# A change to a kernel

A Trainium2 kernel in raw Bass. Each change is traced through the code before it is run; then its result is given, and at the end why.

## The inputs

From the reference program:

~~~python
D_MODEL = 1024
BATCH = 1
SEQ = 512
DEPTH = 1
DEC_BATCH = 8
DEC_SEQ = 1
PAST_LEN = 1024
PAGE_SIZE = 128
HEAD_DIM = 64
POOL_WINDOWS = (2, 4, 8, 16)
POOL_WIDTH = D_MODEL // 4
POOL_GROUP = POOL_WIDTH // len(POOL_WINDOWS)
POOL_STATE = max(POOL_WINDOWS) - 1
NSA_WIDTH = D_MODEL // 2
NSA_HEADS = NSA_WIDTH // HEAD_DIM
NSA_KV_HEADS = 2
NSA_REP = NSA_HEADS // NSA_KV_HEADS
N_BRANCH = 3
CMP_BLOCK = 32
CMP_STRIDE = 16
CMP_HIDDEN = 2 * HEAD_DIM
SEL_BLOCK = 64
SEL_TOPK = 16
CMP_PER_SEL = SEL_BLOCK // CMP_STRIDE
WINDOW = 512
FORCE_BONUS = 1000.0
MEM_LEN = 256
MEM_WIDTH = D_MODEL - POOL_WIDTH - NSA_WIDTH
MEM_HEADS = 4
MEM_HEAD_DIM = MEM_WIDTH // MEM_HEADS
ROPE_DIM = HEAD_DIM // 4
ROPE_THETA = 500000.0
N_EXPERT_GROUPS = 4
EXPERTS_PER_GROUP = 8
TOP_K_INNER = 2
EXPERT_FF = 512
Q_BLOCK = 128
N_KV_SLOTS = 4
NSA_KV_WIDTH = N_BRANCH * 2 * NSA_KV_HEADS * HEAD_DIM
GATE_WIDTH = NSA_HEADS * N_BRANCH
EPS = 1e-6
~~~

The reference program's inputs, by name, type and shape:

~~~text
x_prompt: float32 [1, 512, 1024]
x_sample: float32 [8, 1, 1024]
cache_kv: float32 [1, 80, 128, 4, 2, 64]
cache_win: float32 [1, 8, 512, 2, 2, 64]
state_pool: float32 [1, 8, 15, 256]
cache_mem_kv: float32 [1, 8, 256, 2, 4, 64]
page_table: int32 [8, 8]
mem_prompt: float32 [1, 256, 1024]
g_attn: float32 [1, 1024]
w_in: float32 [1, 1024, 1816]
g_q: float32 [1, 64]
g_k: float32 [1, 3, 64]
pe_cmp: float32 [1, 2, 32, 64]
w_cmp1: float32 [1, 2, 2048, 128]
w_cmp2: float32 [1, 2, 128, 64]
w_pool: float32 [1, 4, 64, 64]
s_pool: float32 [1, 256]
g_mem: float32 [1, 1024]
w_mem_kv: float32 [1, 1024, 512]
g_mq: float32 [1, 64]
g_mk: float32 [1, 64]
g_mix: float32 [1, 1024]
w_out: float32 [1, 1024, 1024]
g_ffn: float32 [1, 1024]
w_router1: float32 [1, 1024, 4]
b_router1: float32 [1, 4]
w_router2: float32 [1, 1024, 4, 8]
b_router2: float32 [1, 4, 8]
w_gate: float32 [1, 4, 8, 1024, 512]
w_up: float32 [1, 4, 8, 1024, 512]
w_down: float32 [1, 4, 8, 512, 1024]
~~~

## The kernel

This version passes the check below. Parts that the changes do not touch are left out, as marked.

~~~python
from contextlib import ExitStack
import concourse.bass as bass
from concourse import mybir
F32 = mybir.dt.float32
BF16 = mybir.dt.bfloat16
I32 = mybir.dt.int32
U32 = mybir.dt.uint32
ALU = mybir.AluOpType
ACT = mybir.ActivationFunctionType
AX = mybir.AxisListType
P = 128
D = 1024
KD = D // P
T = 512
# ... lines 15 to 17 left out
HD = 64
R, G = 4, 2
H = R * G
# ... lines 21 to 27 left out
TILES = T // P
# ... lines 29 to 32 left out
N_ITEMS = 2 + TILES + 1
ORDER = [0, 1, NB] + list(range(2, NB))
HALVES = [(s, hf) for s in ORDER for hf in range(2 if s < NB else 1)]
KP = ORDER.index(NB)
U0, Q0, K0, M0, V0, G0 = 0, 256, 768, 1152, 1408, 1792
ZW = 1816
ZC = ZW // 4
NG = (V0 - Q0) // HD
FRONT = 2 * ZW + 2 * KD * P + 3 * (V0 - Q0) + HD * MH + 4 * N_ITEMS + 4 * D
NEXP = 32
FF = 512
KF = FF // P
# ... lines 45 to 75 left out
TURN = [3, 2, 1, 0]
# ... lines 77 to 83 left out
def constants():
# ... lines 85 to 100 left out
    for w, win in enumerate(WINDOWS):
# ... lines 102 to 104 left out
        before = ((tout + P - tin < win) & (tout + P - tin > 0)) / np.float32(win)
        first = ((tin <= tout) & (tout - tin < win)) / np.minimum(tout + 1, win).astype(np.float32) - eye
        for j, m in enumerate((own, before, first)):
# ... lines 108 to 142 left out
class Kernel:
# ... lines 144 to 161 left out
    def c(self, at, n, rows=P):
# ... lines 163 to 169 left out
    def project(self):
        nc, I, O = self.nc, self.ins, self.outs
        st = ExitStack()
        first, sample = 2, 3
        n_items = N_ITEMS
        rows = [P, P, P, NB] + [P] * (TILES - 1)
        tile_of = [None, None, 0, TILES] + list(range(1, TILES))
        slot = [0, 1, 0, None, 1, 0, 1]
        early_heads = (3 * ZC - Q0) // HD
        early = self.w_b[:, 0:6 * ZW].rearrange("p (k n) -> p k n", n=ZW)
        late, xT, junk, g_head, stat, scratch, xbuf = self.front_parts(
            (2 * ZW, 2 * KD * P, 2 * (V0 - Q0), V0 - Q0 + HD * MH, n_items * 4, D, 3 * D))
# ... lines 182 to 185 left out
        w_in = [early[:, k, :] for k in range(6)] + [late[:, k, :] for k in range(KD - 6)]
# ... lines 187 to 190 left out
        at = 6 * ZW + D + n_items * NG + 2 * KD
        xTs = self.w_b[:, at:at + KD * NB].rearrange("p (k n) -> p k n", k=KD)
        gstat = self.w_b[:, 6 * ZW + D:6 * ZW + D + n_items * NG].rearrange("p (t n) -> p t n", n=NG)
        g_cols = self.w_b[:, 6 * ZW + D + n_items * NG:6 * ZW + D + n_items * NG + 2 * KD].rearrange("p (j k) -> p j k", j=2)
        S = lambda n: self.sem(n, st)
# ... lines 196 to 201 left out
        ms_ready, rms_ready, sq_ready, gms_ready, grms_ready, z_done, stored = (S(n) for n in (
            "ms_ready", "rms_ready", "sq_ready", "gms_ready", "grms_ready", "z_done", "stored"))
# ... lines 204 to 206 left out
        self.norm_done, self.turned_x, self.z_made, self.z_kept, self.heads_done, self.stored = ms_ready, xT_in_psum, z_in_psum, z_ready, z_done, stored
        memz = self.raw[:, 0, 0, :, :]
        xs = [I["mem"][j * P:(j + 1) * P, :] for j in range(2)] + [I["x"][t * P:t * P + ROWS[t], :] for t in tile_of[first:]]
        def zt(t):
            return memz[:, t, :] if t < first else z[:, tile_of[t], :]
        def turned_rows(t):
            return xTs if t == sample else xT[:, slot[t], :, :]
        def groups(t):
            return (0, MH) if t < first else (Q0, NG)
        chunks = [1, 1] + [4] * (TILES + 1)
        self.z_chunks = sum(chunks)
        self.heads_all = N_ITEMS + 1
        done = lambda t: sum(chunks[:t])
        def in_psum(t, a):
            if t < first:
                return pz[:, t, :]
            return self.ps[32 * a:32 * a + NB, 6 + a // 2, 0:ZC] if t == sample else pz[:, a, 0:ZC]
        def sync(sp):
# ... lines 225 to 231 left out
            for j in range(4):
                sp.dma_start(early[:, 2 * j:2 * j + 2, :] if j < 3 else late[:, :, :], I["w_in"].rearrange("(p k) n -> p k n", k=KD)[:, 2 * j:2 * j + 2, :]).then_inc(win_in[j], 16)
# ... lines 234 to 257 left out
            for n in range(first, n_items):
# ... lines 259 to 265 left out
                dst = kv[at:at + r, :].rearrange("p (b s c) -> p b s c", b=2, s=2)
                sp.dma_start(dst[:, :, 0, :], k3(t, r)[:, 0:2, :]).then_inc(kv_stored, 16)
                sp.wait_ge(z_ready, done(n + 1))
                sp.dma_start(dst[:, :, 1, :], v3(t, r)[:, 0:2, :]).then_inc(kv_stored, 16)
# ... lines 270 to 272 left out
                else:
                    dst = O["win_s"].rearrange("(b n) c -> b n c", b=NB)[:, T - 1, :]
                    sp.dma_start(dst[:, 0:128], k3(t, r)[:, 2, :]).then_inc(stored, 16)
                    sp.dma_start(dst[:, 128:256], v3(t, r)[:, 2, :]).then_inc(stored, 16)
# ... lines 277 to 279 left out
        def gpsimd(pool):
            pool.wait_ge(win_in[3], 16)
            src = I["cache_win"].rearrange("(b n) c -> b (n c)", b=NB)
            dst = O["win_s"].rearrange("(b n) c -> b (n c)", b=NB)
            w = (T - 1) * 256
            pool.dma_start(dst[:, 0:w].rearrange("b (a n) -> b a n", a=7), src[:, 256:256 + w].rearrange("b (a n) -> b a n", a=7)).then_inc(self.moved, 16)
            src = I["state_pool"].rearrange("(b n) c -> b (n c)", b=NB)
            dst = O["pool_s"].rearrange("(b n) c -> b (n c)", b=NB)
            pool.dma_start(dst[:, 0:(STATE - 1) * 256], src[:, 256:STATE * 256]).then_inc(self.moved, 16)
        def vector(dve):
# ... lines 290 to 298 left out
            def take_x(t):
# ... lines 300 to 305 left out
                nc.vector.tensor_tensor(turned_rows(t)[:, :, 0:r], pt[:, :, 0:r], g_cols[:, 1 if t < first else 0, :].unsqueeze(2).broadcast_to([P, KD, r]),
                                        ALU.mult).then_inc(xT_ready, 1)
            def heads(t, lo, hi, part):
# ... lines 309 to 312 left out
                gs = gstat[0:r, t, lo:hi]
# ... lines 314 to 317 left out
                nc.vector.tensor_scalar(gs, gs, 1.0 / HD, EPS, ALU.mult, ALU.add).then_inc(gms_ready, 1)
                dve.wait_ge(grms_ready, part + 1)
                ch.then(nc.vector.reciprocal(gs, gs))
                ch.then(nc.vector.tensor_tensor(b3, b3, gs.unsqueeze(2).broadcast_to([r, n, HD]), ALU.mult))
                last = nc.vector.tensor_tensor(buf, buf, g_head[0:r, V0 - Q0:V0 - Q0 + w] if t < first else g_head[0:r, lo * HD:hi * HD], ALU.mult)
                if t < first or lo > 0:
# ... lines 324 to 330 left out
                if t == first:
# ... lines 332 to 341 left out
            for t in range(n_items):
                if t + 1 < n_items:
                    take_x(t + 1)
                if t + 2 < n_items:
                    norm(t + 2)
                if t < n_items - 1:
                    heads(t, 0, groups(t)[1], t)
            heads(n_items - 1, 0, early_heads, n_items - 1)
            heads(n_items - 1, early_heads, NG, n_items)
        def scalar(act):
            act.dma_start(g_cols[:, :, :], I["g_rows"].rearrange("j (p k) -> p j k", k=KD)).then_inc(gains_in, 16)
            def root(t):
                act.wait_ge(ms_ready, t + 1)
                nc.scalar.activation(stat[0:rows[t], t, 2:3], stat[0:rows[t], t, 1:2], ACT.Sqrt).then_inc(rms_ready, 1)
            def keep(t, a):
                act.wait_ge(z_in_psum, done(t) + a + 1)
                dst = memz[:, t, :] if t < first else zt(t)[0:rows[t], a * ZC:(a + 1) * ZC]
                if t != sample:
                    nc.scalar.activation(dst, in_psum(t, a), ACT.Copy, scale=stat[0:rows[t], t, 3:4]).then_inc(z_ready, 1)
                else:
                    nc.scalar.copy(dst, in_psum(t, a)).then_inc(z_ready, 1)
# ... lines 363 to 367 left out
            def roots(t, lo, hi, part):
                act.wait_ge(gms_ready, part + 1)
                nc.scalar.activation(gstat[0:rows[t], t, lo:hi], gstat[0:rows[t], t, lo:hi], ACT.Sqrt).then_inc(grms_ready, 1)
            root(0)
            root(1)
            for t in range(n_items - 1):
# ... lines 374 to 379 left out
                if t + 2 < n_items:
                    root(t + 2)
                roots(t, 0, n, t)
                if t + 2 == sample:
                    act.wait_ge(rstd_ready, sample + 1)
                    x = xin[sample][0:NB, :]
                    nc.scalar.activation(x, x, ACT.Copy, scale=stat[0:NB, sample, 3:4]).then_inc(row_scaled, 1)
            t = n_items - 1
            act.wait_ge(rstd_ready, n_items)
            act.wait_ge(xT_in_psum, n_items)
            for b in range(2):
                self.load_new_keys(act, b)
            for a in range(3):
                keep(t, a)
            act.wait_ge(z_ready, done(t) + 3)
            squares(t, 0, early_heads, t)
            roots(t, 0, early_heads, t)
# ... lines 397 to 403 stand in the diff
                if t != sample:
                    pe.wait_ge(x_in[t], 16)
                else:
                    pe.wait_ge(row_scaled, 1)
                if t >= 1:
                    pe.wait_ge(xT_ready, t)
                for k in range(KD):
                    ins = nc.tensor.transpose(pt[:, k, 0:r], x[0:r, k:D:KD], self.c(C_ID, r, r))
                ins.then_inc(xT_in_psum, 1)
            def bank_free(t, a):
                if t == first and a < 2:
                    pe.wait_ge(z_ready, a + 1)
                if t > sample:
                    pe.wait_ge(z_ready, done(first if t == sample + 1 else t - 1) + a + 1)
            def product(t, a, k):
                r = rows[t]
                rhs = w_in[k][:, a * ZC:(a + 1) * ZC] if t >= first else w_mem[:, k, :]
# ... lines 421 to 425 left out
            for t in range(n_items):
                if first < t < n_items - 1:
                    turn(t + 1)
                pe.wait_ge(xT_ready, t + 1)
                if t < first:
# ... lines 431 to 436 left out
                elif t == first or t == sample:
                    for a in range(4):
                        bank_free(t, a)
                    for k in range(KD):
                        if t == first and k % 2 == 0:
                            pe.wait_ge(win_in[k // 2], 16)
                        for a in range(4):
                            product(t, a, k)
                        if t == first and k == 5:
                            turn(t + 1)
                else:
                    for a in range(chunks[t]):
                        bank_free(t, a)
# ... lines 450 to 456 stand in the diff
        if s == NB:
            for c in range(2):
                sp.dma_start(dst[:, c, :, 0:256], self.outs["kv_p"][256 * c:256 * c + 256, 0:256].rearrange("(p t) c -> p t c", t=2)).then_inc(self.kv_in[i % 4], 16)
            return
        src = self.ins["cache_kv"].rearrange("(g p t) c -> g p (t c)", p=64, t=2)
        for pg in range(4):
            at = sp.value_load(self.pages[0:1, bass.ds(s * NB + 4 * hf + pg, 1)], min_val=0, max_val=src.shape[0] - 1)
            half = slice(64 * (pg % 2), 64 * (pg % 2) + 64)
            sp.dma_start(dst[half, pg // 2, :, :].rearrange("p t c -> p (t c)"),
                         src[bass.ds(at, 1), :, :].rearrange("g p c -> (g p) c")).then_inc(self.kv_in[i % 4], 16)
    def load_new_keys(self, act, b):
        srcw = self.ins["cache_win"].rearrange("(b p j) c -> b p j c", b=NB, j=4)
        srcm = self.ins["cache_mem"].rearrange("(b p j) c -> b p j c", b=NB, j=2)
        act.dma_start(self.winK[:, b % 2, :, :], srcw[b, :, :, 0:128]).then_inc(self.wk_in[b % 2], 16)
# ... lines 471 to 477 stand in the diff
        raw, w1 = self.raw, self.w1
        kvc = self.xg.rearrange("p u (c a t d) -> p u c a t d", c=2, a=4, t=2)
        NG3 = 3 * G * NC_S
        xk, KsT, KwT, KmT, gxk, _, xv, gxv, _, Q, Qm, w2, w2pad, imp, scb, sst, kTn, gat, g64, hbias, zb, _, winK, memK = self.front_parts(
            (3072, 1024, 512, 512, NG3, 182, 3072, NG3, 290, NB * 72, 2 * NB * 36, 128, 256, 96, 64, 16, 16, 24, 3, 2, 256, 35, 1024, 1024))
        XT = [a.rearrange("p (s g r m) -> p s g r m", s=3, g=G, r=8) for a in (xk, xv)]
        gx = [gxk, gxv]
        gt = self.os_buf[:, 0:2 * NG3].rearrange("p (q n) -> p q n", q=2)
        KmT = KmT.rearrange("p (a n) -> p a n", a=2)
        winK = self.winK = winK.rearrange("p (u j c) -> p u j c", u=2, j=4)
        memK = self.memK = memK.rearrange("p (u j c) -> p u j c", u=2, j=2)
# ... lines 489 to 493 left out
        zb = zb[0:1, :].bitcast(BF16)
# ... lines 495 to 497 left out
        v_in, w_in_, zeroed, steps_d, vs_ready, xt_cleared, pe_ready = (S(n) for n in (
            "v_in", "cmp_w_in", "zeroed", "stream_dve", "vs_ready", "xt_cleared", "pe_ready"))
        small_in_psum, q_ready, turned, out_a, out_d, sorted_ = (S(n) for n in (
            "small_in_psum", "q_ready", "turned", "out_a", "out_d", "sorted"))
# ... lines 502 to 504 left out
        om_in_psum, om_ready = S("om_in_psum"), S("om_ready")
        scored, cs_in_psum, ec, pc, imp_in_psum, es, ps_ready, pT_in_psum, pT_ready, o_in_psum, oT_ready, os_in_psum = (S(n) for n in (
            "scored", "cs_in_psum", "ec", "pc", "imp_in_psum", "es", "ps_ready", "pT_in_psum", "pT_ready", "o_in_psum", "oT_ready", "os_in_psum"))
        win_taken, sel_taken = S("win_taken"), S("sel_taken")
        ps, z = self.ps, self.z
        win0, misc, hid, cmp_ = ps[:, 2, :], ps[:, 3, :], ps[:, 6, :], ps[:, 7, :]
        kcT, vc = self.kcT, self.vc
        smp = TILES
        units = {s: 8 if s < NB else 2 for s in ORDER}
        first = {s: sum(units[r] for r in ORDER[:j]) for j, s in enumerate(ORDER)}
        NUNIT = sum(units.values())
        half_of = {h: i for i, h in enumerate(HALVES)}
# ... lines 517 to 523 stand in the diff
            return first[s] + (2 if s == NB else 5 + hf)
        def half_free(eng, i):
            eng.wait_ge(sorted_, i + 1)
            eng.wait_ge(vs_ready, sum(s < NB for s, _ in HALVES[:i + 1]))
            eng.wait_ge(turned, after_half(i))
        late = self.w_a[:, 2048:6144]
        Vm = [self.w_a[:, at:at + 2048].rearrange("p (b j d) -> p b j d", b=4, j=2) for at in (6144, 0)]
        ssb, swb, smb = late[0:64, 0:1040], late[0:64, 1040:1568], late[0:32, 2400:2656]
        pTw = late[:, 1568:1824].rearrange("p (a b) -> p a b", a=4)
        pTm = late[:, 1824:1888].rearrange("p (a b) -> p a b", a=2)
        pTs = late[:, 1888:2400].rearrange("p (a b) -> p a b", a=8)
        dgn = late[0:64, 2656:2784].rearrange("p (a b) -> p a b", a=2)
        nw = late[0:NB, 2784:2912].rearrange("p (a b) -> p a b", a=2)
        oa, om = late[:, 2912:3168], late[:, 3168:3680]
        pTc = late[0:64, 3680:3744]
        zb2 = late[0:1, 3744:4000].bitcast(BF16)
        tops = late[0:64, 4000:4017]
        marks = {}
# ... lines 542 to 556 stand in the diff
                    at = (2 * G) * NC_S + NC_P + 1
                    ch.then(nc.vector.tensor_copy(hbias[:, q:q + 1], ps[:, 6 + q, at:at + 1]))
                x, t = gx[q], gt[:, q, :]
                ch.then(nc.vector.tensor_scalar(x, ps[:, 6 + q, 0:NG3], hbias[:, q:q + 1], None, ALU.add))
                ch.then(nc.vector.tensor_tensor(t, x, x, ALU.mult))
                ch.then(nc.vector.tensor_scalar(t, t, 0.044715, 1.0, ALU.mult, ALU.add))
                nc.vector.tensor_tensor(t, t, x, ALU.mult).then_inc(hx_ready, 1)
                dve.wait_ge(he_ready, 2 * j + q + 1)
                nc.vector.scalar_tensor_tensor(x, t, 1.0, x, ALU.add, ALU.mult).then_inc(gel_ready, 1)
            def keep_k(j):
                dve.wait_ge(kc_in_psum, j + 1)
                nc.vector.tensor_copy(kcT[:, 3 * j:3 * j + 3, 0:NC_S], ps[:, 6, 0:3 * NC_S].rearrange("p (s n) -> p s n", s=3)).then_inc(kc_ready, 1)
# ... lines 569 to 571 left out
            dve.wait_ge(self.heads_done, self.heads_all)
            out(0)
            dve.wait_ge(zeroed, 6)
# ... lines 575 to 581 left out
            for g in range(G):
# ... lines 583 to 593 left out
            def peak(j, rows, src, mark):
                ch.then(nc.vector.tensor_reduce(sst[0:rows, j, 0:1], src, AX.X, ALU.max))
# ... lines 596 to 605 left out
            for s in ORDER[1:3]:
                out(s)
            for j in range(2):
                a, b, c = ORDER[3 * j + 3:3 * j + 6]
# ... lines 610 to 666 left out
        def sync(sp):
            sp.wait_ge(self.turned_x, N_ITEMS)
            sp.wait_ge(self.norm_done, N_ITEMS)
# ... lines 670 to 684 left out
        def gpsimd(pool):
# ... lines 686 to 699 left out
            pool.wait_ge(self.turned_x, N_ITEMS)
            pool.wait_ge(self.norm_done, N_ITEMS)
            nc.gpsimd.memset(zb, 0.0).then_inc(zeroed, 1)
            nc.gpsimd.memset(Q, 0.0).then_inc(zeroed, 1)
            nc.gpsimd.memset(Qm[:, :, :], 0.0).then_inc(zeroed, 1)
            nc.gpsimd.memset(w2pad[:, :, :], 0.0).then_inc(zeroed, 1)
            nc.gpsimd.memset(scb[:, :], 0.0).then_inc(zeroed, 1)
            nc.gpsimd.memset(imp[:, :, :], 0.0).then_inc(zeroed, 1)
            def sort(i):
                s, hf = HALVES[i]
                self.half_in(pool, i)
                r, h = HALVES[i - 2]
                pool.wait_ge(turned, first[r] + 2 * h + 2)
                take_kv(i)
                take_vs(i)
# ... lines 715 to 720 stand in the diff
            pool.wait_ge(xt_cleared, 2)
# ... lines 722 to 731 stand in the diff
                for b in range(NB):
                    pool.dma_start(g64[H * b:H * b + H, :], self.gate_dram[b].rearrange("(q c) -> c q", q=3)).then_inc(gate_in, 16)
            for i in range(6, len(HALVES)):
                sort(i)
            pool.wait_ge(turned, NUNIT)
# ... lines 737 to 751 stand in the diff
            def tanh(j, q):
                act.wait_ge(hx_ready, 2 * j + q + 1)
                nc.scalar.activation(gt[:, q, :], gt[:, q, :], ACT.Tanh, scale=0.7978845608028654).then_inc(he_ready, 1)
            out(0)
            act.wait_ge(gclamp, 1)
            nc.scalar.activation(gat[:, :], gat[:, :], ACT.Exp, scale=-1.0).then_inc(gexp, 1)
            for s in ORDER[1:3]:
                out(s)
            for j in range(2):
                a, b, c = ORDER[3 * j + 3:3 * j + 6]
                tanh(j, 0)
# ... lines 763 to 768 left out
            for g in range(2):
                nc.scalar.copy(swb[32 * g:32 * g + 32, 1:512], ps[64:96, g, 1:512]).then_inc(win_taken, 1)
# ... lines 771 to 773 left out
            for g in range(2):
                for hf in range(2):
                    nc.scalar.copy(ssb[32 * g:32 * g + 32, 512 * hf:512 * hf + 512], ps[32 * hf:32 * hf + 32, g, :]).then_inc(sel_taken, 1)
# ... lines 777 to 786 left out
            nc.scalar.copy(late[:, 1568:1824], ps[:, 5, 0:256])
            nc.scalar.copy(pTc[0:NC_S, :], ps[0:NC_S, 5, 256:320])
            nc.scalar.copy(late[:, 1824:1888], ps[:, 5, 448:512])
            nc.scalar.copy(nw[:, 1, :], ps[0:NB, 5, 384:448]).then_inc(pT_ready, 1)
            act.wait_ge(pT_in_psum, 2)
            nc.scalar.copy(late[:, 1888:2400], ps[:, 4, :])
            nc.scalar.copy(nw[:, 0, :], hid[0:NB, 256:320]).then_inc(pT_ready, 1)
            tanh(2, 1)
            act.wait_ge(om_in_psum, 4)
            nc.scalar.copy(om, ps[:, 0, :]).then_inc(om_ready, 1)
            act.wait_ge(os_in_psum, 1)
            nc.scalar.copy(self.o_s[:, 512:768], ps[0:NB, 5, 0:256])
        def tensor(pe):
# ... lines 800 to 807 stand in the diff
                    pe.wait_ge(sorted_, i + 1)
                    for c in range(4):
                        src = kvc[:, i % 2, c % 2, 2 * (u % 2) + c // 2, :, :].rearrange("p t d -> p (t d)")
                        ins = nc.tensor.transpose(dst[:, 128 * c:128 * c + 128], src, ident(P))
                elif u < 6:
                    i = half_of[s, u - 4]
                    for c in range(4):
                        ins = nc.tensor.transpose(dst[:, 128 * c:128 * c + 128], raw[:, i % 4, c // 2, c % 2, 256:384], ident(P))
                elif u == 6:
                    pe.wait_ge(wk_in[s % 2], 16 * (s // 2 + 1))
                    for c in range(4):
                        ins = nc.tensor.transpose(dst[:, 128 * c:128 * c + 128], winK[:, s % 2, c, :], ident(P))
                else:
                    pe.wait_ge(mk_in[s % 2], 16 * (s // 2 + 1))
                    for c in range(4):
                        ins = nc.tensor.transpose(dst[:, 128 * c:128 * c + 128], memK[:, s % 2, c % 2, 128 * (c // 2):128 * (c // 2) + 128], ident(P))
                ins.then_inc(turned, 1)
            def small():
                for r in range(R):
                    nc.tensor.transpose(cmp_[:, 8 * r:8 * r + 8], z[0:NB, smp, Q0 + 128 * r:Q0 + 128 * r + 128], ident(NB))
                for j in range(2):
                    nc.tensor.transpose(cmp_[:, 32 + 8 * j:40 + 8 * j], z[0:NB, smp, M0 + 128 * j:M0 + 128 * j + 128], ident(NB))
                for j in range(2):
                    ins = nc.tensor.transpose(cmp_[:, 48 + 8 * j:56 + 8 * j], z[0:NB, smp, K0 + 128 * (j + 1):K0 + 128 * (j + 2)], ident(NB))
                ins.then_inc(small_in_psum, 1)
            def compress(j, q, taps):
# ... lines 834 to 841 stand in the diff
                        pe.wait_ge(q_ready, 1)
                    else:
                        pe.wait_ge(kc_ready if q == 0 else vc_ready, j)
                for l in taps:
                    ins = nc.tensor.matmul(ps[:, 6 + q, 0:NG3], w1[:, q, l, :],
                                           XT[q][:, :, :, l % 8, l // 8:l // 8 + NC_S].rearrange("p s g m -> p (s g) m"), start=(l == 0), stop=(l == 15))
                if l == 15:
                    ins.then_inc(hid_in_psum, 1)
            add = dict(start=False, stop=False, skip_group_check=True)
            def score(s, part):
                g = s // 4
                q = Q[:, 64 * s + 32 * g:64 * s + 32 * g + 32]
# ... lines 854 to 861 stand in the diff
                    for a in range(2):
                        nc.tensor.matmul(ps[96:128, 0, 0:MEM], Qm[:, a, 32 * s:32 * s + 32], KmT[:, a, :], **add)
                elif part == 3:
                    for a in range(2):
                        ins = nc.tensor.matmul(misc[32 * g:32 * g + 32, 64 + a:65 + a], q, kTn[:, a, s:s + 1], **add)
                    ins.then_inc(scored, 1)
            def blocks_k(j):
                pe.wait_ge(gel_ready, 2 * j + 1)
                gk = gx[0].rearrange("p (s g n) -> p g s n", s=3, g=G)
                for g in range(G):
                    ins = nc.tensor.matmul(ps[:, 6, 0:3 * NC_S], w2pad[:, g, :], gk[:, g, :, :], start=(g == 0), stop=(g == 1))
                ins.then_inc(kc_in_psum, 1)
            def blocks_v(j):
                pe.wait_ge(gel_ready, 2 * j + 2)
# ... lines 876 to 898 stand in the diff
                if j in (4, 7):
                    blocks_k(j // 3 - 1)
                    blocks_v(j // 3 - 1)
            compress(2, 0, range(16))
            score(NB - 1, 1)
            score(NB - 1, 3)
            compress(2, 1, range(4))
            blocks_k(2)
            compress(2, 1, range(4, 6))
            pe.wait_ge(kc_ready, 3)
            for i in range(4):
                for g in range(2):
# ... lines 911 to 925 left out
            pe.wait_ge(zeroed, 7)
            nc.tensor.matmul(win0, zb2[0:1, 0:128], zb2[0:1, :], start=True, stop=False, skip_group_check=True)
            pe.wait_ge(sel_taken, 4)
            nc.tensor.matmul(ps[:, 0, :], zb2[0:1, 0:128], zb2[0:1, :], start=True, stop=False, skip_group_check=True)
# ... lines 930 to 963 left out
                    ins.then_inc(o_in_psum, 1)
            for n, (src, bank, wide) in ((1, (om, 5, 256)), (0, (oa, 4, 128))):
                if n == 1:
                    pe.wait_ge(om_ready, 1)
                else:
                    pe.wait_ge(oT_ready, 1)
                for c in range(H if n == 0 else MH):
                    for u in range(2):
                        v = src[:, wide * u + (64 * (c % 2) if n == 0 else 64 * c):][:, 0:64]
                        ins = nc.tensor.matmul(ps[0:NB, bank, 64 * c:64 * c + 64], self.c(C_SEL + NB * (8 * u + c), NB), v, start=(u == 0), stop=(u == 1))
            ins.then_inc(os_in_psum, 1)
# ... lines 975 to 981 stand in the diff
            project[2](dve)
            stream[2](dve)
        @block.sync
        def _(sp):
            project[0](sp)
            stream[0](sp)
        @block.gpsimd
        def _(pool):
            project[1](pool)
            stream[1](pool)
        @block.scalar
        def _(act):
            project[3](act)
            stream[3](act)
        @block.tensor
        def _(pe):
            project[4](pe)
            stream[4](pe)
# ... lines 1000 to 1021 left out
    def kept(self):
        keep, NT = self.spare[:, HALF:], TILES + 1
        one, total, rank, pw, row = (keep[:, sum(KEEP[:j]):sum(KEEP[:j + 1])] for j in range(5))
        return one.rearrange("p (t k e) -> p t k e", t=NT, k=2), total, rank, pw.rearrange("p (t k) -> p t k", t=NT), row
    def load_mix(self, sp):
        I = self.ins
        sp.dma_start(self.w_pool, I["w_pool"].rearrange("(a p) d -> p a d", a=2)).then_inc(self.mix_consts_in, 16)
        sp.dma_start(self.state[0:NB * STATE, :], I["state_pool"]).then_inc(self.mix_consts_in, 16)
        with self.nc.allow_non_contiguous_dma("1280 gains"):
            for a, n, src in ((KD, 2, 2 * D), (0, KD, 0)):
                sp.dma_start(self.cols[:, a:a + n], I["mix_rows"][src:src + n * P].rearrange("(k p) -> p k", p=P)).then_inc(self.cols_in, 16)
# ... lines 1033 to 1038 left out
    def attend(self):
        nc, I, O = self.nc, self.ins, self.outs
        st = ExitStack()
        S = lambda n: self.sem(n, st)
        ps, z = self.ps, self.z
# ... lines 1044 to 1057 left out
        (mz_in, gclamp, gexp, steps, turned, out_a, out_d) = (S(n) for n in (
# ... lines 1059 to 1076 left out
        units = [(t, kind, rs) for t in TURN
                 for kind, rs in [("cmp", range(R))] + [("sel", range(r, r + fit[t])) for r in range(0, R, fit[t])]
                 + [("mem", range(R))] + [("win", range(r, r + fit[t])) for r in range(0, R, fit[t])]]
        NU = len(units)
        values = [(t, kind, k) for t in TURN for kind in ("cmp", "sel", "mem", "win") for k in range(t + 1 if kind in ("sel", "win") else 1)]
        NV = len(values)
        need = [max(u for u in range(NU) if units[u][0:2] == values[v][0:2]) for v in range(NV)]
# ... lines 1084 to 1087 left out
        for p, t in enumerate(TURN):
            base, n, more, k = units.index((t, "cmp", range(R))), R // fit[t], R // fit[TURN[p + 1]] + 1 if p + 1 < TILES else 0, t + 2
# ... lines 1090 to 1095 left out
        before_u = {u: last_of[(TURN[pos[t] - back(kind)], kind)] for u, (t, kind, _) in enumerate(units) if pos[t] >= back(kind)}
# ... lines 1097 to 1099 left out
        misc_before = lambda v: sum(at < v for at in misc_at.values())
        misc_in = lambda v: [m for m in misc if misc_at[m] == v]
        ended = lambda v: sum(e < v for e in end_of)
# ... lines 1103 to 1114 left out
        def shape(u):
            t, kind, rs = units[u]
# ... lines 1117 to 1120 left out
        def prob(u):
            t, kind, rs = units[u]
# ... lines 1123 to 1174 left out
        def tensor(pe):
            for n, (srcs, _) in enumerate(pre):
                if n == len(pre) - 1:
                    pe.wait_ge(mz_in, 32)
                if n >= 2:
                    pe.wait_ge(out_d if n % 2 else out_a, n // 2)
                for c, src in enumerate(srcs):
                    ins = nc.tensor.transpose(ps[:, 4 + n % 2, 128 * c:128 * c + 128], src, ident)
                ins.then_inc(turned, 1)
            def score(u):
                t, kind, rs = units[u]
# ... lines 1186 to 1190 left out
                if kind == "cmp":
                    for r in range(R):
                        for g in range(G):
# ... lines 1194 to 1202 left out
                else:
                    w = (t + 1) * P
                    for i, r in enumerate(rs):
                        for g in range(G):
# ... lines 1207 to 1226 left out
            def value(v):
# ... lines 1228 to 1238 left out
                for j in range(2):
                    hs = slice(64 * j, 64 * j + 64)
                    if kind == "cmp":
                        ins = nc.tensor.matmul(ps[hs, 6, :], self.vc[0:NC_P, KP, hs], pT[0:NC_P, v % 2, j, :], start=True, stop=False, skip_group_check=True)
                    elif kind == "mem":
                        for hp in range(2):
                            h = 2 * hp + j
                            for m in range(2):
                                c = 128 * (2 * hp + m)
                                ins = nc.tensor.matmul(ps[hs, 7, 128 * hp:128 * hp + 128], mz[:, m, 256 + 64 * h:320 + 64 * h], pT[:, v % 2, j, c:c + 128],
                                                       start=(m == 0), stop=(m == 1), skip_group_check=True)
                    else:
                        V = V0 + 128 * (1 if kind == "sel" else 2) + 64 * j
                        ins = nc.tensor.matmul(ps[hs, 6, :], z[:, k, V:V + 64], pT[:, v % 2, j, :], start=False, stop=(v in end_of), skip_group_check=True)
# ... lines 1253 to 1257 left out
            def windows():
                pe.wait_ge(self.bands_in, 16)
                band = lambda w, j, n=P: bands[:, C_BAND + (3 * w + j) * P:C_BAND + (3 * w + j) * P + n]
                for w in range(4):
                    rows = slice(64 * (w % 2), 64 * (w % 2) + 64)
                    for t in range(TILES):
                        u = z[:, t, U0 + 64 * w:U0 + 64 * w + 64]
                        ins = nc.tensor.matmul(ps[rows, 6 + w // 2, P * t:P * t + P], u, band(w, 0 if t else 2), start=True, stop=(t == 0), skip_group_check=True)
                        if t:
                            u = z[:, t - 1, U0 + 64 * w:U0 + 64 * w + 64]
                            ins = nc.tensor.matmul(ps[rows, 6 + w // 2, P * t:P * t + 16], u, band(w, 1, 16), start=False, stop=True, skip_group_check=True)
# ... lines 1269 to 1291 left out
            def sample_turn():
                n = NB * STATE
                for w in range(4):
                    out = ps[64 * (w % 2):64 * (w % 2) + 64, 7, half + NB * (w // 2):half + NB * (w // 2) + NB]
                    nc.tensor.matmul(out, state[0:n, 64 * w:64 * w + 64], bands[0:n, C_PST + NB * w:C_PST + NB * w + NB], start=True, stop=False, skip_group_check=True)
                    nc.tensor.matmul(out, z[0:NB, TILES, U0 + 64 * w:U0 + 64 * w + 64], bands[0:NB, C_PDG + NB * w:C_PDG + NB * w + NB], start=False, stop=True, skip_group_check=True)
# ... lines 1298 to 1300 left out
            def sample_y():
                pe.wait_ge(rs_out, 1)
                for a in range(2):
                    for b in range(2):
                        rows = slice(64 * b, 64 * b + 64)
                        ins = nc.tensor.matmul(ps[rows, 7, half + 16 + NB * a:half + 16 + NB * a + NB], w_pool[rows, a, :], rT[rows, a, T:NTOK], start=True, stop=True, skip_group_check=True)
                ins.then_inc(ys_in_psum, 1)
            def ssq(a):
                pe.wait_ge(squared, squares.index(a) + 1)
                if a == 0:
                    for i, (k0, k1) in enumerate(((0, 2), (2, 6), (6, 8))):
                        for k in range(k0, k1):
                            ins = nc.tensor.matmul(ps[:, 7, half + 96 + NB * i:half + 96 + NB * i + NB], ones, sqT[:, k, 0:NB], start=(k == k0), stop=(k == k1 - 1), skip_group_check=True)
                else:
                    for i, (k0, k1) in enumerate(((2, 6), (6, 8))):
                        for k in range(k0, k1):
                            ins = nc.tensor.matmul(ps[:, 7, half + P * i:half + P * i + P], ones, sqT[:, k, :], start=(k == k0), stop=(k == k1 - 1), skip_group_check=True)
                ins.then_inc(ssq_in_psum, 1)
            pe.wait_ge(out_a, PRE_A)
            pe.wait_ge(out_d, PRE_D)
# ... lines 1321 to 1350 left out
        def vector(dve):
            ch = Chain(dve, steps)
            nc.vector.tensor_scalar(gate[:, :, :], z[:, 0:TILES, G0:G0 + 24], -80.0, None, ALU.max).then_inc(gclamp, 1)
            for n in range(1, len(pre), 2):
                dve.wait_ge(turned, n + 1)
                if n in queries:
                    nc.vector.tensor_scalar(pre[n][1], ps[:, 5, :], -SCALE, None, ALU.mult).then_inc(out_d, 1)
                else:
                    nc.vector.tensor_copy(pre[n][1], ps[:, 5, :]).then_inc(out_d, 1)
# ... lines 1360 to 1363 left out
            def peak(u):
                t, kind = units[u][0:2]
# ... lines 1366 to 1391 left out
            def factor(u):
                t, kind, rs = units[u]
# ... lines 1394 to 1501 left out
        def scalar(act):
            act.wait_ge(gclamp, 1)
            nc.scalar.activation(gate[:, :, :], gate[:, :, :], ACT.Exp, scale=-1.0).then_inc(gexp, 1)
            for n in range(0, len(pre), 2):
                act.wait_ge(turned, n + 1)
                nc.scalar.activation(pre[n][1], ps[:, 4, :], ACT.Copy, scale=-SCALE if n in queries else 1.0).then_inc(out_a, 1)
            def exp(u):
                t, kind = units[u][0:2]
# ... lines 1510 to 1530 left out
            def take(v):
# ... lines 1532 to 1536 left out
                nc.scalar.copy(pT[0:rows, v % 2, 0, :], ps[0:rows, 4, :]).then_inc(pT_a, 1)
            def out(p):
# ... lines 1539 to 1541 left out
                nc.scalar.copy(mT[:, 2:6, t * P:t * P + P], ps[:, 6, :].rearrange("p (k n) -> p k n", k=4))
                nc.scalar.copy(mT[:, 6:8, t * P:t * P + P], ps[:, 7, 0:256].rearrange("p (k n) -> p k n", k=2)).then_inc(o_out, 1)
            def root(a):
                act.wait_ge(ms_ready, squares.index(a) + 2)
                nc.scalar.activation(rms_of[a], rms_of[a], ACT.Sqrt).then_inc(root_ready, 1)
# ... lines 1547 to 1550 left out
            nc.scalar.copy(rT[:, 0, 0:T], ps[:, 6, :]).then_inc(rT_a, 1)
# ... lines 1552 to 1562 left out
            for v in range(NV):
# ... lines 1564 to 1577 left out
                if v == 13:
                    act.wait_ge(ms_ready, 1)
                    nc.scalar.activation(rows_p, rows_p, ACT.Sqrt).then_inc(root_ready, 1)
# ... lines 1581 to 1588 left out
    def mix(self):
        nc, I, O = self.nc, self.ins, self.outs
        st = ExitStack()
        S = lambda n: self.sem(n, st)
        ps = self.ps
# ... lines 1594 to 1601 left out
        room, at = self.front[:, 4 * D + KD * NTOK:], 0
        lg, ro, both, prod, hot_tok, hot_w, slot_hot = (room[:, sum(ROUTE[:j]):sum(ROUTE[:j + 1])] for j in range(7))
# ... lines 1604 to 1610 left out
        hcount = [sum(4 if t == TILES else 1 + (t == OUT_ORDER[-1]) for t in OUT_ORDER[2:i + 1]) for i in range(NT)]
# ... lines 1612 to 1739 left out
        def scalar(act):
            def route(i):
# ... lines 1742 to 1745 left out
                nc.scalar.copy(hT[:, i % 2, :, 0:r], ps[:, 4:6, :].rearrange("p a (k t) -> p (a k) t", t=P)[:, :, 0:r]).then_inc(hT_ready, 1)
            for i, t in enumerate(OUT_ORDER):
                r = ROWS[t]
                if t == TILES:
                    act.wait_ge(h_in_psum, hcount[i])
                    for a in range(4):
                        ins = nc.scalar.copy(spread[0:r, 256 * a:256 * a + 256], ps[32 * a:32 * a + r, 2 * (i % 2), 0:256])
# ... lines 1753 to 1756 left out
                nc.scalar.activation(sq[0:r, 1:2], sq[0:r, 0:1], ACT.Sqrt).then_inc(hroot, 1)
# ... lines 1758 to 1760 left out
        def vector(dve, last_scale):
# ... lines 1762 to 1764 left out
            def first_top(dst, src, order, n, tmp):
                wide = lambda a: a.broadcast_to([P, NT, n])
                ranks = wide(self.c(order, n).unsqueeze(1))
                ch.then(nc.vector.tensor_reduce(tmp[:, :, 0:1], src, AX.X, ALU.max))
                ch.then(nc.vector.tensor_tensor(dst, src, wide(tmp[:, :, 0:1]), ALU.is_equal))
                ch.then(nc.vector.tensor_tensor(dst, dst, ranks, ALU.mult))
                ch.then(nc.vector.tensor_reduce(tmp[:, :, 1:2], dst, AX.X, ALU.max))
                ch.then(nc.vector.tensor_tensor(dst, ranks, wide(tmp[:, :, 1:2]), ALU.is_equal))
# ... lines 1773 to 1915 left out
    def gate_or_up(self, u, j):
        return self.units[u % RING][j].rearrange("p (k f) -> p k f", k=KD // 2)
    def down_half(self, u, h):
        return self.units[u % RING][h].rearrange("p (j d) -> p j d", d=D)
    def load_unit(self, sp, u, parts=(0, 1)):
        n, m = u // 3, u % 3
        if m < 2:
            src = self.ins[("w_gate", "w_up")[m]].rearrange("(e p k) f -> e p k f", p=P, k=KD)[n]
            for j in parts:
                sp.dma_start(self.gate_or_up(u, j), src[:, 4 * j:4 * j + 4, :]).then_inc(self.unit_in[j][u % RING], 16)
        else:
            src = self.ins["w_down"].rearrange("(e h p j) d -> e p h j d", h=2, p=P, j=KF // 2)[n]
            for j in parts:
                sp.dma_start(self.down_half(u, j), src[:, j, :, :]).then_inc(self.unit_in[j][u % RING], 16)
# ... lines 1930 to 1933 left out
    def experts(self):
        nc, I, O = self.nc, self.ins, self.outs
        st = ExitStack()
        S = lambda n: self.sem(n, st)
        ps, xg, xg_in, unit_in = self.ps, self.xg, self.xg_in, self.unit_in
# ... lines 1939 to 1947 left out
        rows = O["y"].rearrange("n (a d) -> (n a) d", a=2)
# ... lines 1949 to 1958 left out
        o_prod, o_slot_hot, o_tile_hot, o_many, o_scan, o_place, o_row, o_last = (self.w_b[:, sum(o_sizes[:j]):sum(o_sizes[:j + 1])] for j in range(8))
# ... lines 1960 to 2016 left out
        def tensor(pe):
            def turn(out, rows, chunks):
                m, w = rows.shape
                ident = self.consts[0:m, C_ID:C_ID + m]
                for k in range(chunks):
                    dst, src = ps[:, out, m * k:m * k + m], rows[:, k:w:chunks]
                    if k == 0:
                        ins = nc.tensor.matmul(dst, src, ident, start=True, stop=True)
                    else:
                        ins = nc.tensor.transpose(dst, src, ident)
# ... lines 2027 to 2215 left out
    def run(self):
        nc = self.nc
        sb = self.sb
        with self.stack:
# ... lines 2220 to 2230 left out
            self.ps = self.stack.enter_context(nc.psum_tensor("ps", [P, 8, 512], F32))
# ... lines 2232 to 2249 left out
            room = sb("room", [P, FRONT + (TILES + 1) * ZW])
# ... lines 2251 to 2254 left out
            self.units = [halves(w[:, UNIT * j:UNIT * j + UNIT]) for w in (self.w_a, self.w_b) for j in range(3)]
            self.units += [halves(room[:, at:at + UNIT]) for at in (late + HALF, late + HALF + UNIT, 0, UNIT)]
            self.units.append([self.spare[:, 0:HALF], room[:, late:late + HALF]])
            self.project_and_stream(ExitStack())
            self.attend_to_experts()
def kernel(**inputs):
# ... lines 2261 to 2264 left out
    heads = [g * R + r for r in range(R) for g in range(G)]
    col = lambda base, unit, order: [base + o * unit + j for o in order for j in range(unit)]
    kv = 768
    order = (list(range(256)) + col(256, HD, heads)
             + [kv + ((br * 2 + 0) * G + g) * HD + j for br in range(3) for g in range(G) for j in range(HD)]
             + list(range(1560, 1816))
             + [kv + ((br * 2 + 1) * G + g) * HD + j for br in range(3) for g in range(G) for j in range(HD)]
             + [1536 + h * 3 + br for br in range(3) for h in heads])
    mixed = list(range(256)) + col(256, HD, heads) + list(range(768, 1024))
    arrays = {
# ... lines 2275 to 2280 left out
        "g_head": np.concatenate([np.tile(f["g_q"][0], H), np.repeat(f["g_k"][0][:, None], G, 1).reshape(-1),
# ... lines 2282 to 2312 left out
~~~

## The check

Each version is built for the chip and then run in the instruction-level simulator with its race detector on. The run must end, and the outputs must be finite and agree with the reference within bounds. A version can fail by a data race, a semaphore race, a deadlock, NaN or inf, wrong values, a read of memory that it has not written, or a refusal by the build. The simulator fills memory that was never written with NaN and refuses most reads of bytes that still belong to an earlier tile. The race detector takes semaphore waits and drains, with what follows from them, as order. Queue order serves between TensorE's matmuls and transposes, except in the row-tile case below; on another engine it does not order a compute instruction's write after an earlier compute instruction's read, whatever the distance. It also counts as data races, when nothing orders them, two engines on one PSUM bank and 32-partition quadrant, reads included; two matmuls from different row tiles of one tiling mode into one bank and quadrant; and two Pool instructions in which different Q7 cores both read or both write the same 16 partitions, the cores being counted from each operand's start partition. A wait on an engine's compute instruction covers its earlier compute instructions. Most reads of SBUF or PSUM bytes last written under another tensor's name are refused, padding included.

## Change 1, to the kernel above

~~~diff
--- before.py
+++ after.py
@@ -397,7 +397,10 @@
             keep(t, 3)
             act.wait_ge(z_ready, done(t) + 4)
             squares(t, early_heads, NG, n_items)
-            roots(t, early_heads, NG, n_items)
+        def last_roots(act):
+            t = n_items - 1
+            act.wait_ge(gms_ready, n_items + 1)
+            nc.scalar.activation(gstat[0:rows[t], t, early_heads:NG], gstat[0:rows[t], t, early_heads:NG], ACT.Sqrt).then_inc(grms_ready, 1)
         def tensor(pe):
             def turn(t):
                 r, x = rows[t], xin[t]
@@ -450,7 +453,7 @@
                         for k in range(KD):
                             product(t, a, k)
         st.close()
-        return sync, gpsimd, vector, scalar, tensor
+        return sync, gpsimd, vector, scalar, tensor, last_roots
     def load_half(self, sp, i):
         s, hf = HALVES[i]
         dst = self.raw[:, i % 4, :, :, :]
@@ -471,7 +474,7 @@
         act.dma_start(self.memK[:, b % 2, :, :], srcm[b, :, :, 0:256]).then_inc(self.mk_in[b % 2], 16)
     def half_in(self, eng, i):
         eng.wait_ge(self.kv_in[i % 4], sum(32 if HALVES[j][0] == NB else 64 for j in range(i % 4, i + 1, 4)))
-    def stream(self):
+    def stream(self, last_roots):
         nc, I, O = self.nc, self.ins, self.outs
         st = ExitStack()
         S = lambda n: self.sem(n, st)
@@ -517,7 +520,18 @@
         slot_of = {s: j % 3 for j, s in enumerate(ORDER)}
         place = {s: j for j, s in enumerate(ORDER)}
         early = units[ORDER[0]]
-        bank_of = [4 + n % 2 if n < early else (4, 5, 2)[(n - early) % 3] for n in range(NUNIT)]
+        bank_of = [(4, 5, 2, 6, 0, 1, 3, 4)[n] if n < early else (5, 2, 4)[(n - early) % 3] for n in range(NUNIT)]
+        on_act = [n in (0, 2, 4, 5, 6) if n < early else n % 2 == 0 for n in range(NUNIT)]
+        by_act = lambda n: sum(on_act[0:n])
+        by_dve = lambda n: n - by_act(n)
+        hands_over = 4
+        def target(s, u):
+            if u < 4:
+                return XT[u % 2][:, slot_of[s], :, :, 32 * (u // 2):32 * (u // 2) + 32]
+            return (KsT[:, 0:512], KsT[:, 512:1024], KwT[:, :], KmT[:, :, :].rearrange("p a n -> p (a n)"))[u - 4]
+        def turned_unit(s, u):
+            src = ps[:, bank_of[first[s] + u], :]
+            return src.rearrange("p (g m r) -> p g r m", g=G, r=8) if u < 4 else src
         earlier = [max((m for m in range(n) if bank_of[m] == bank_of[n]), default=None) for n in range(NUNIT)]
         def after_half(i):
             s, hf = HALVES[i]
@@ -542,15 +556,10 @@
         def vector(dve):
             ch = Chain(dve, steps_d)
             def out(s):
-                for u in range(1, units[s], 2):
-                    dve.wait_ge(turned, first[s] + u + 1)
-                    src = ps[:, bank_of[first[s] + u], :]
-                    if u < 4:
-                        dst = XT[u % 2][:, slot_of[s], :, :, 32 * (u // 2):32 * (u // 2) + 32]
-                        src = src.rearrange("p (g m r) -> p g r m", g=G, r=8)
-                    else:
-                        dst = KsT[:, 512:1024] if u == 5 else KmT[:, :, :].rearrange("p a n -> p (a n)")
-                    nc.vector.tensor_copy(dst, src).then_inc(out_d, 1)
+                for u in range(units[s]):
+                    if not on_act[first[s] + u]:
+                        dve.wait_ge(turned, first[s] + u + 1)
+                        nc.vector.tensor_copy(target(s, u), turned_unit(s, u)).then_inc(out_d, 1)
             def gelu(j, q):
                 dve.wait_ge(hid_in_psum, 2 * j + q + 1)
                 if j == 0:
@@ -715,6 +724,8 @@
             pool.wait_ge(self.z_made, self.z_chunks)
             for i in range(2):
                 take_vs(i)
+            for i in range(2, 4):
+                sort(i)
             pool.wait_ge(self.heads_done, self.heads_all)
             for q in range(2):
                 nc.gpsimd.memset(XT[q][:, 2, :, :, 32:64], 0.0).then_inc(xt_cleared, 1)
@@ -722,10 +733,9 @@
             pool.wait_ge(self.w1_in, 32)
             for q in range(2):
                 nc.gpsimd.tensor_copy(XT[q][:, 2, 0, :, 32:34], self.pe_pos[:, q, :].rearrange("p (a r) -> p r a", r=8)).then_inc(pe_ready, 1)
-            sort(2)
             pool.wait_ge(gsig, 1)
             pool.dma_start(self.gate_dram, gat[:, :]).then_inc(gate_out, 16)
-            for i in range(3, 6):
+            for i in range(4, 6):
                 sort(i)
             pool.wait_ge(gate_out, 16)
             with nc.allow_non_contiguous_dma("192 gates"):
@@ -737,15 +747,12 @@
             nc.gpsimd.memset(zb2, 0.0).then_inc(zeroed, 1)
         def scalar(act):
             def out(s):
-                for u in range(0, units[s], 2):
-                    act.wait_ge(turned, first[s] + u + 1)
-                    src = ps[:, bank_of[first[s] + u], :]
-                    if u < 4:
-                        dst = XT[u % 2][:, slot_of[s], :, :, 32 * (u // 2):32 * (u // 2) + 32]
-                        src = src.rearrange("p (g m r) -> p g r m", g=G, r=8)
-                    else:
-                        dst = KsT[:, 0:512] if u == 4 else KwT[:, :]
-                    nc.scalar.copy(dst, src).then_inc(out_a, 1)
+                for u in range(units[s]):
+                    if s == ORDER[0] and u == hands_over:
+                        last_roots(act)
+                    if on_act[first[s] + u]:
+                        act.wait_ge(turned, first[s] + u + 1)
+                        nc.scalar.copy(target(s, u), turned_unit(s, u)).then_inc(out_a, 1)
                 if s + 2 < NB:
                     act.wait_ge(turned, first[s] + 8)
                     self.load_new_keys(act, s + 2)
@@ -800,8 +807,11 @@
             ident = lambda n, at=0: self.consts[at:at + n, C_ID + at:C_ID + at + n]
             def turn(s, u):
                 n = first[s] + u
+                if n == 2:
+                    pe.wait_ge(self.z_kept, self.z_chunks)
                 if earlier[n] is not None:
-                    pe.wait_ge(out_d if earlier[n] % 2 else out_a, earlier[n] // 2 + 1)
+                    m = earlier[n]
+                    pe.wait_ge(out_a if on_act[m] else out_d, by_act(m + 1) if on_act[m] else by_dve(m + 1))
                 dst = ps[:, bank_of[n], :]
                 if u < 4:
                     i = half_of[s, u // 2]
@@ -834,8 +844,8 @@
                 if taps[0] == 0:
                     last = ORDER[3 * j + 2]
                     upto = first[last] + min(4, units[last])
-                    pe.wait_ge(out_a, upto // 2)
-                    pe.wait_ge(out_d, upto // 2)
+                    pe.wait_ge(out_a, by_act(upto))
+                    pe.wait_ge(out_d, by_dve(upto))
                     if j == 0:
                         pe.wait_ge(self.w1_in, 32)
                         pe.wait_ge(pe_ready, 2)
@@ -854,8 +864,8 @@
                 if part == 1:
                     if s == 0:
                         pe.wait_ge(q_ready, 1)
-                    pe.wait_ge(out_a, (first[s] + 8) // 2)
-                    pe.wait_ge(out_d, (first[s] + 8) // 2)
+                    pe.wait_ge(out_a, by_act(first[s] + 8))
+                    pe.wait_ge(out_d, by_dve(first[s] + 8))
                     nc.tensor.matmul(ps[0:32, g, :], q, KsT[:, 0:512], **add)
                     nc.tensor.matmul(ps[32:64, g, :], q, KsT[:, 512:1024], **add)
                     nc.tensor.matmul(ps[64:96, g, :], q, KwT[:, :], **add)
@@ -876,23 +886,25 @@
                 for c in range(3 * G):
                     ins = nc.tensor.matmul(ps[0:NC_S, 7, 64 * c:64 * c + 64], gx[1][:, NC_S * c:NC_S * c + NC_S], w2[:, 1, :], start=True, stop=True)
                 ins.then_inc(vc_in_psum, 1)
+            pe.wait_ge(self.heads_done, N_ITEMS - TILES + 1)
+            small()
             for j, s in enumerate(ORDER):
                 before = None if j == 0 or ORDER[j - 1] == NB else ORDER[j - 1]
                 for u in range(min(4, units[s])):
                     turn(s, u)
+                    if j == 1 and u == 1:
+                        pe.wait_ge(zeroed, 6)
+                        for n in range(early):
+                            if bank_of[n] in (0, 1, 3):
+                                pe.wait_ge(out_a if on_act[n] else out_d, by_act(n + 1) if on_act[n] else by_dve(n + 1))
+                        for a in (0, 1, 3):
+                            nc.tensor.matmul(ps[:, a, :], zb[0:1, 0:128], zb[0:1, :], start=True, stop=False, skip_group_check=True)
                     if before is not None:
                         score(before, u)
                 if s == NB:
                     score(before, 3)
                 for u in range(4, units[s]):
                     turn(s, u)
-                if j == 0:
-                    pe.wait_ge(zeroed, 6)
-                    pe.wait_ge(self.z_kept, self.z_chunks)
-                    for a in (0, 1, 3):
-                        nc.tensor.matmul(ps[:, a, :], zb[0:1, 0:128], zb[0:1, :], start=True, stop=False, skip_group_check=True)
-                    pe.wait_ge(self.heads_done, N_ITEMS - TILES + 1)
-                    small()
                 if j in (2, 5):
                     compress(j // 3, 0, range(16))
                     compress(j // 3, 1, range(16))
@@ -975,7 +987,8 @@
         st.close()
         return sync, gpsimd, vector, scalar, tensor
     def project_and_stream(self, st):
-        project, stream = self.project(), self.stream()
+        project = self.project()
+        stream = self.stream(project[5])
         block = st.enter_context(self.nc.Block("project_and_stream"))
         @block.vector
         def _(dve):
~~~

### Trace

1. Hunks in order.
   - Project ACT: the last `roots` becomes `last_roots` (`gms_ready`, `grms_ready`, `gstat`), and `project` returns it.
   - `stream` takes `last_roots`.
   - Tables: `bank_of`, `on_act`, `by_act`, `by_dve`, `target`, `turned_unit`.
   - DVE `out` follows the tables.
   - Pool: `sort(2)` and `sort(3)` move before the `heads_done` wait; the later loop is 4..5.
   - ACT `out` follows the tables and calls `last_roots` at u=4 of sample 0.
   - PE `turn`: `z_kept` wait at n=2, new counts for bank reuse.
   - PE `compress` and `score`: new counts.
   - PE main: `small()` moves first; zeroing of banks 0, 1, 3 moves to after `turn(1,1)`.
   - `project_and_stream`: plumbing.

2. Numbers. ORDER = [0,1,8,2,...,7]. `first` is 0 for sample 0, 8 for 1, 16 for 8, 18 for 2; NUNIT = 66. Banks of n=0..7 are 4,5,2,6,0,1,3,4. From n=8 they run 5,2,4. ACT owns 0,2,4,5,6 and DVE owns 1,3,7, so `by_act(8)`=5 and `by_dve(8)`=3. From n=8 even units go to ACT: `by_act(18)`=10, `by_dve(18)`=8, sum 18.

3. Do the first units hit banks the projection still uses? The product banks are `pz[:, a]`, and the sample row uses banks 6 and 7. The definitions of `pz` and `pt` are left out; `bank_free` and the old bank tables fit 0..3 and 4..5. Units 0 and 1 use 4 and 5. The last `pt` read by DVE precedes `xT_ready` 7, which PE waited for before the last product. Unit 2 (bank 2) has `pe.wait_ge(self.z_kept, self.z_chunks)`, and this wait also covers units 4, 5, 6 in banks 0, 1, 3. Unit 3 (bank 6) comes after it too.

4. `small()` writes bank 7 before that wait. Bank 7 held the sample's chunks. `bank_free` at t=5 waits `z_ready` for done(4)+a+1 = 11..14, past all ten increments up to the sample, so ACT's reads are over. Its source z rows need the sample's heads: `heads_done` ≥ 7-4+1 = 4, the count after heads(3). Both hold.

5. Bank reuse. n=7 (bank 4) follows n=0: `out_a` ≥ `by_act(1)` = 1. n=8 (5) follows n=1: `out_d` ≥ 1. n=9 (2) follows n=2: `out_a` ≥ `by_act(3)` = 2. n=10 (4) follows n=7: `out_d` ≥ 3. A middle one: n=30 is bank 5 ((22)%3=1 gives 2, so bank 2); its predecessor is n=27, odd, on DVE, count `by_dve(28)`=13. The label "bank 5" is corrected to bank 2. Last: n=65 is bank 5, n=64 bank 4, n=63 bank 2. `score(7,1)` waits for all 66, so zeroing `win0` (bank 2) afterwards meets no open read.

6. Zeroing moved: does a score reach banks 0, 1, 3 first? For j=1 the calls are turn(1,0), score(0,0), turn(1,1), zeroing, score(0,1). `score` acts only for part 1 and part 3, so score(0,0) emits nothing. Zeroing waits `zeroed` 6 and `out_a` 3, 4, 5 for n=4, 5, 6; all three are ACT units, so the bank readers are finished. The removed block's waits were `zeroed` 6, `z_kept`, `heads_done` 4; each is present again. `compress(0,0)` writes bank 6 after counts of 18 units, which include n=3; its bank 7 partner has `q_ready`, after the DVE read of `small`'s output.

7. ACT writes at u=0 and u=2 now precede the last head gains. Is a projection buffer overwritten? Projection front offsets: late 0..3632, xT ..5680, junk ..7984, g_head ..9392. Stream: xk 0..3072, KsT ..4096, KwT ..4608, KmT ..5120, xv from 5680. ACT's units 0 and 2 write xk, units 4, 5, 6 write KsT and KwT, all inside late and xT. Their PE readers precede `turned`, since one wait on a PE instruction covers earlier ones. Units 1 and 3, which land in xv over junk and g_head, are DVE's, behind `dve.wait_ge(self.heads_done, self.heads_all)`. No overlap remains open.

8. Deadlock through `last_roots`? DVE's final heads need `grms_ready` 8. ACT gives it after `turned` 3 and `gms_ready` 8. `gms_ready` 8 needs ACT's squares, issued before. `turned` 3 needs `sorted_` 2 and `z_kept`; all `keep` calls precede the stream. `sorted_` 2 needs halves 0 and 1 loaded. Could the sync queue hold those loads behind the store of the last keys, which waits for the heads? The load lines of sync, and the Pool lines that take halves 0 and 1, are left out. Pool's own place for them is ahead of `sort`, whose first call is 2, and apparently ahead of the `turned_x` wait, which suggests early loads. This new cycle would be real only if the loads follow that store; no printed line shows it.

9. Pool's moved sorts: sort(2) waits `turned` 2, sort(3) `turned` 4. Units 2 and 3 need only `sorted_` 2 and `z_kept`. So neither depends on Pool's later `heads_done` wait. Unit 8 needs `sorted_` 3 and unit 10 needs `sorted_` 4, both given before `gsig`. sort(4) waits `turned` 10, which comes without it. `gsig` follows `out(0)`, needing `turned` 8. No cycle here.

10. Do sort(2) and sort(3) write bytes live before `heads_done`? `take_kv` writes `kvc` slots 0 and 1, freed by `turned` 2 and 4. `take_vs` has an unprinted destination. gstat lies at `w_b` 11920..12046; a value half is 512 columns and halves 2 and 3 sit low if the layout follows order. Halves 0 and 1 were already taken before the heads finished. The destination cannot be confirmed.

11. Semaphores of `project` used after `st.close()`: its emitters always ran after the close, and `z_ready` serves the stream, so `last_roots` adds nothing new. `gms_ready` 8 matches the former part 7. Operands stay legal: ACT and DVE read PSUM, Pool none. K tiles: KsT rewritten at unit 4 of sample 1 is ordered by `turned` after score(0,1).

12. Forecast: no fault follows from printed lines. The riskiest new access is ACT's early copy into `XT[0]`, closed by `act.wait_ge(turned, ...)` after all products. The remaining doubt is the load order in sync and the destination of `take_vs`. A pass is expected.

Verdict before the run: it passes the check (chance of passing: 77 in 100).

### Result

The version passed the check. It also gave the right result on a Trainium2 chip.

## Why change 1 passed

A near version failed with a data race:

~~~text
RaceCondition: Single-core race (core 0)
WRITE(room) without proper synchronization with prior op READ(room) which is DVE instruction #99, but this WRITE is only synchronized with DVE instructions through #91.
Prior Instruction I-222 : DVE TensorTensor wait:S[dve_step_49]>=38 out=[dt.float32@room_set+19220:[[22596, 128], [64, 14], [1, 8]]] in=[dt.float32@room_set+5680:[[22596, 128], [1, 112]], dt.float32@room_set+5792:[[22596, 128], [1, 112]]] op=AluOpType.subtract 
Current Instruction I-1724 : ACT TensorCopy wait:S[turned_77]>=2 out=[dt.float32@room_set+5680:[[22596, 128], [64, 16], [1, 32]]] in=[dt.float32@ps_set+2560:[[4096, 128], [256, 2], [1, 8], [8, 32]]]  update:S[out_a_78]++1
~~~

From that version to this one:

~~~diff
--- before.py
+++ after.py
@@ -522,5 +522,5 @@
         early = units[ORDER[0]]
         bank_of = [(4, 5, 2, 6, 0, 1, 3, 4)[n] if n < early else (5, 2, 4)[(n - early) % 3] for n in range(NUNIT)]
-        on_act = [n < early - 2 if n < early else n % 2 == 0 for n in range(NUNIT)]
+        on_act = [n in (0, 2, 4, 5, 6) if n < early else n % 2 == 0 for n in range(NUNIT)]
         by_act = lambda n: sum(on_act[0:n])
         by_dve = lambda n: n - by_act(n)
~~~

The easiest place to break is the early copy-out of sample 0 into `XT[1]`. ACT now starts `out(0)` before the last heads are finished, because it calls `last_roots` only at `hands_over = 4`. `XT[1]` is `xv` at room column 5680, where the projection's `junk` began, and DVE's last `heads` passes appear to work there still.

The near version had `n < early - 2`, so ACT copied units 0 to 5. Its message fits unit 1:
- The source `ps_set+2560` is bank 5 (2560/512), `bank_of[1]`.
- The wait is `turned`>=2.
- The output is at `room+5680`.

The conflicting access is DVE #99, reading 5680 and 5792, while ACT was ordered only through DVE #91. `turned` says nothing about the head work of DVE that comes later.

The passing line `n in (0, 2, 4, 5, 6)` gives units 1 and 3, the two that write `XT[1]`, to DVE. DVE's `out(0)` stands after `dve.wait_ge(self.heads_done, self.heads_all)`. ACT's share of sample 0 lands in `xk` (units 0 and 2), `KsT` (units 4 and 5) and `KwT` (unit 6), all below 4608, inside the old `late` and `xT`. PE read those before `turned`. The deciding rule comes from the message and the check: a write needs a wait that covers the other engine's earlier read.

The trace in hindsight. The forecast was right. Step 7 decided it: it placed `xv` at 5680 over `junk` and `g_head`, gave units 1 and 3 to DVE, and quoted the `heads_done` wait. The near version's race confirms this. Step 12 ranked ACT's copy into `XT[0]` as the riskiest access, though the near run shows `XT[1]` was the place that breaks. No step's conclusion is false, but step 7 overstates one detail: units 1 and 3 of sample 0 write slot 0 of `xv`, columns 5680 to 6704, which lies over `junk` alone; only slot 2 of `xv` reaches `g_head` at 7984. Steps 8 and 10 rested on left-out lines (the sync load order, the destination of `take_vs`), and step 10's half size was a guess. The pass settles that neither a deadlock nor a checker-visible race arises there in this version; the chip run gave right values too.

To carry over. When copy-outs are re-dealt between engines and one engine starts before the previous phase ends, check for each unit which old buffer its destination overlaps, and that the engine now writing it waits on the old buffer's last reader.
